# A change to a kernel

A Trainium2 kernel in Tile. Each change is traced through the code before it is run; then its result is given, and at the end why.

## The inputs

From the reference program:

~~~python
D_MODEL = 1024
BATCH = 1
SEQ = 1024
DEPTH = 1
DEC_BATCH = 8
DEC_SEQ = 1
PAST_LEN = 1024
PAGE_SIZE = 128
N_MEM = 256
NSA_HEADS = 8
NSA_KV_HEADS = 2
NSA_GROUP = NSA_HEADS // NSA_KV_HEADS
HEAD_DIM = 64
CMP_BLOCK = 32
CMP_STRIDE = 16
SEL_BLOCK = 64
SEL_TOP = 16
WINDOW = 512
Q_BLOCK = 128
N_KV_SLOTS = 4
FORCE_BONUS = 1e4
GLA_HEADS = 4
GLA_DK = 64
GLA_DV = 128
GLA_GATE_RANK = 16
GLA_GATE_TAU = 16.0
GLA_CHUNK = 64
X_HEADS = 4
X_HEAD_DIM = 128
N_BUCKETS = 32
MAX_DISTANCE = 128
D_FF = 2816
CONV_W = 3
N_BRANCH = 3
EPS = 1e-6
NEG_INF = -1e30
TINY = 1e-30
NSA_QW = NSA_HEADS * HEAD_DIM
NSA_KVW = 6 * NSA_KV_HEADS * HEAD_DIM
NSA_GW = 3 * NSA_HEADS
GLA_KW = GLA_HEADS * GLA_DK
GLA_VW = GLA_HEADS * GLA_DV
X_W = X_HEADS * X_HEAD_DIM
IN_SIZES = (NSA_QW, NSA_KVW, NSA_GW, GLA_KW, GLA_KW, GLA_VW, GLA_GATE_RANK, GLA_VW, X_W, N_BRANCH * D_MODEL)
D_IN = sum(IN_SIZES)
kernel_name = 'nsa_gla_memory_hybrid_step'
~~~

The reference program's inputs, by name, type and shape:

~~~text
x_prompt: float32 [1, 1024, 1024]
x_sample: float32 [8, 1, 1024]
cache_kv: float32 [80, 128, 4, 2, 64]
cache_win: float32 [8, 512, 2, 2, 64]
state_gla: float32 [8, 4, 64, 128]
state_conv: float32 [8, 2, 2816]
cache_mem: float32 [8, 256, 2, 4, 128]
page_table: int32 [8, 8]
mem_prompt: float32 [1, 256, 1024]
g_mix: float32 [1024]
w_in: float32 [1024, 6440]
g_nsa_q: float32 [64]
g_nsa_k: float32 [3, 64]
cmp_k_pe: float32 [32, 64]
cmp_k_w1: float32 [32, 64, 64]
cmp_k_w2: float32 [64, 64]
cmp_v_pe: float32 [32, 64]
cmp_v_w1: float32 [32, 64, 64]
cmp_v_w2: float32 [64, 64]
rel_bias: float32 [32, 8]
w_gla_gate: float32 [16, 256]
b_gla_gate: float32 [256]
g_gla_o: float32 [128]
g_mem: float32 [1024]
w_mem_kv: float32 [1024, 1024]
g_x_q: float32 [128]
g_x_k: float32 [128]
w_nsa_out: float32 [512, 1024]
w_gla_out: float32 [512, 1024]
w_x_out: float32 [512, 1024]
w_o: float32 [1024, 1024]
g_ffn: float32 [1024]
w_up: float32 [1024, 5632]
conv_w: float32 [3, 2816]
conv_b: float32 [2816]
w_down: float32 [2816, 1024]
~~~

## The kernel

This version passes the check below. Parts that the changes do not touch are left out, as marked.

~~~python
from contextlib import ExitStack
import numpy as np
import concourse.bass as bass
import concourse.tile as tile
from concourse import mybir
FT = mybir.dt.float32
FR = mybir.dt.float32r
I32 = mybir.dt.int32
AF = mybir.ActivationFunctionType
OP = mybir.AluOpType
AX = mybir.AxisListType
PSUM = bass.MemoryType.PSUM
DRAM = bass.MemoryType.DRAM
P = 128
D = 1024
S = 1024
NB = 8
NT = S + NB
CHS = ((0, 384), (384, 768), (768, NT))
CW = 384
T_NAT = 2
T_NSA = (1, 0, 1, 0)
T_DEC = (1, 1, 1, 1, 2)
T_X = 1
T_XD = 1
T_GLA = 2
EPS = 1e-6
NEG = -1e30
FF = 2816
FT_N = FF // P
XS = 128 ** -0.5
C_Q, C_KV, C_G, C_GQ, C_GK, C_GV, C_LR, C_R, C_XQ, C_M = (
    0, 512, 1280, 1304, 1560, 1816, 2328, 2344, 2856, 3368)
SW = 1602
W_SEL, W_WIN, W_CMP = 0, 1025, 1538
def _bucket(rel):
    n = np.maximum(rel, 0)
    nf = np.maximum(n, 1).astype(np.float32)
    large = 16 + (np.log(nf / np.float32(16)) / np.float32(np.log(8.0)) * np.float32(16)).astype(np.int32)
    return np.where(n < 16, n, np.minimum(large, 31))
def _onehot(rel, ok):
    rel = np.asarray(rel).reshape(-1)
    ok = np.broadcast_to(np.asarray(ok).reshape(-1), rel.shape)
    m = np.zeros((33, rel.size), np.float32)
    m[np.where(ok, _bucket(rel), 32), np.arange(rel.size)] = 1.0
    return m
def _const_tables():
# ... lines 48 to 80 left out
    wi = 8 * c8 + j8
# ... lines 82 to 93 left out
    oh = np.concatenate([dec, cx, near, far], 1)
    return big, off, oh
_BIG, _OFF, _OH = _const_tables()
O_CX, O_NEAR, O_FAR = SW, SW + 2032, SW + 2032 + 383
N_OH = _OH.shape[1]
def body(ctx, tc, A):
    nc = tc.nc
    V, SC, G, PE, SY = nc.vector, nc.scalar, nc.gpsimd, nc.tensor, nc.sync
    def pool(name, side=None):
        return tc.tile_pool(name=name, bufs=1, side=side, reuse_waits="tile")
    cp = ctx.enter_context(pool("cp"))
    wp = ctx.enter_context(pool("wp"))
    dp = ctx.enter_context(tc.tile_pool(name="dp", bufs=1, space=DRAM))
    pd = ctx.enter_context(tc.tile_pool(name="pd", bufs=2, space=PSUM))
    pt = ctx.enter_context(tc.tile_pool(name="pt", bufs=2, space=PSUM))
    ps = ctx.enter_context(tc.tile_pool(name="ps", bufs=3, space=PSUM))
    po = ctx.enter_context(tc.tile_pool(name="po", bufs=1, space=PSUM))
    def bank_d():
        return pd.tile([P, 512], FT, name="bd")
    def bank_t():
        return pt.tile([P, 512], FT, name="bt")
    def bank_s():
        return ps.tile([P, 512], FT, name="bs")
    def bank_o():
        return po.tile([P, 512], FT, name="bo")
    cb = cp.tile([P, _BIG.shape[1]], FT, name="cb")
    SY.dma_start(cb[:, :192], A["big"][:, :192])
    def C(name, rows=P):
        o, w = _OFF[name]
        return cb[:rows, o:o + w]
    ident = C("id")
    def tr(out, in_):
        k, m = in_.shape
        if m > 64:
            PE.transpose(out, in_, ident[:k, :k])
        else:
            PE.matmul(out, in_, ident[:k, :k], start=True, stop=True)
    flip = [0]
    def copy(out, in_):
        flip[0] ^= 1
        if flip[0]:
            SC.activation(out, in_, AF.Copy)
        else:
            V.tensor_copy(out, in_)
    def pcopy(out, in_):
        G.tensor_scalar(out, in_, 1.0, 0.0, op0=OP.mult, op1=OP.add)
    def rstd_of(pl, ss, n, dim):
        v = pl.tile([P, n], FT, name=f"rv{n}", bufs=2)
        r = pl.tile([P, n], FT, name=f"rr{n}", bufs=2)
        k = ss.shape[0]
        V.tensor_scalar(v[:k], ss, 1.0 / dim, EPS, op0=OP.mult, op1=OP.add)
        G.tensor_tensor(r[:k], v[:k], C("mhalf")[:k, :n], op=OP.pow)
        return r
    def split(hi, lo, src):
        SC.activation(hi, src, AF.Copy)
        V.tensor_tensor(lo, src, hi.bitcast(FT), op=OP.subtract)
    def weights(kt, fill):
        raw = wp.tile([P, 1024], FT, name="wraw", bufs=3)
        hi = wp.tile([P, 1024], FR, name="whi", bufs=2)
        lo = wp.tile([P, 1024], FR, name="wlo", bufs=2)
        fill(raw.rearrange("p (k m) -> p k m", m=P)[:, :kt])
        n = kt * P
        split(hi[:, :n], lo[:, :n], raw[:, :n])
        return hi.rearrange("p (k m) -> p k m", m=P), lo.rearrange("p (k m) -> p k m", m=P)
    def mm3(out, w, ah, al, kt):
        n, last = 0, 3 * kt - 1
        for k in range(kt):
            for a, b in ((w[0], ah), (w[0], al), (w[1], ah)):
                PE.matmul(out, a[:, k], b(k), start=n == 0, stop=n == last)
                n += 1
    def dense(kt, fill, ah, al, evac, chunks=(0, 1, 2), bank=None):
        w = weights(kt, fill)
        for c in chunks:
            c0, c1 = CHS[c]
            b = (bank or bank_d)()
            cs = slice(c0, c1)
            mm3(b[:, :c1 - c0], w, lambda k: ah(k)[:, cs], lambda k: al(k)[:, cs], kt)
            evac(c, cs, b[:, :c1 - c0])
    def dense_cm(jobs, ah, al):
        ws = [weights(8, fill) for fill, _ in jobs]
        for c, (c0, c1) in enumerate(CHS):
            for w, (_, evac) in zip(ws, jobs):
                b = bank_d()[:, :c1 - c0]
                mm3(b, w, lambda k: ah(k)[:, c0:c1], lambda k: al(k)[:, c0:c1], 8)
                evac(c, slice(c0, c1), b)
    def colfill(wap, c0):
        v = wap.rearrange("(k p) m -> p k m", p=P)
        return lambda raw: SY.dma_start(raw, v[:, :, c0:c0 + P])
    def bcast(pl, name, ap, n):
        t = pl.tile([P, n], FT, name=name)
        SY.dma_start(t, bass.AP(tensor=ap.tensor, offset=ap.offset, ap=[[0, P], [1, n]]))
        return t
    def norm_block(pl, xt, k, gb, hi, lo, t0):
        sq = pl.tile([P, D], FT, name="nsq", bufs=1)
        ss = pl.tile([P, 1], FT, name="nss", bufs=2)
        SC.activation(sq[:k], xt[:k], AF.Square, accum_out=ss[:k])
        r = rstd_of(pl, ss[:k], 1, D)
        xn = pl.tile([P, D], FT, name="nxn", bufs=2)
# ... lines 192 to 198 left out
    def rstd_heads(pl, tag, src, k, n, d):
        sq = pl.tile([P, n * d], FT, name=f"sq{tag}", bufs=2)
        SC.activation(sq[:k], src, AF.Square)
        ss = pl.tile([P, n], FT, name=f"ss{tag}", bufs=2)
        V.tensor_reduce(ss[:k], sq[:k].rearrange("p (a d) -> p a d", d=d), axis=AX.X, op=OP.add)
        return rstd_of(pl, ss[:k], n, d)
    gates = cp.tile([P, 9, 24], FT, name="gates")
    odec = cp.tile([P, 3, 4, NB], FT, name="odec")
    bfar = cp.tile([P, 8], FT, name="bfar")
    gqb = cp.tile([P, 64], FT, name="gqb")
    gkb = cp.tile([P, 3, 64], FT, name="gkb")
    pec = cp.tile([64, 2], FT, name="pec")
    gsm = cp.tile([P, 6, NB], FT, name="gsm")
    d_cx = dp.tile([8, 8, 2032], FT, name="d_cx")
    d_near = dp.tile([8, P, 383], FT, name="d_near")
    d_win = dp.tile([S, 256], FT, name="d_win")
    d_q = dp.tile([S, 512], FT, name="d_q")
    d_dec = dp.tile([NB, 1280], FT, name="d_dec")
    d_lr = dp.tile([16, NT], FT, name="d_lr")
    d_z = dp.tile([16 * P, NT], FT, name="d_z")
    d_g = dp.tile([24 * P, NT], FT, name="d_g")
    d_o = [dp.tile([512, S], FT, name=f"d_o{i}") for i in range(3)]
    d_v = dp.tile([NB, 512], FT, name="d_v")
    d_x1 = dp.tile([NT, D], FT, name="d_x1")
# ... lines 223 to 229 left out
    w_in = A["w_in"].rearrange("(k p) m -> p k m", p=P)
    hctx = ExitStack()
    hp = hctx.enter_context(pool("hp"))
    h_hi = hp.tile([P, 8, NT], FR, name="h_hi")
    h_lo = hp.tile([P, 8, NT], FR, name="h_lo")
    w1 = hp.tile([P, 2, 8, 2, 64], FT, name="w1")
    w2 = hp.tile([64, 2, 64], FT, name="w2")
    hh = lambda k: h_hi[:, k]
    hl = lambda k: h_lo[:, k]
    def fill_steps():
        def raw_copy(scale=1.0):
            return lambda o, b: SC.activation(o, b, AF.Copy, scale=scale)
        def silu2(o, b):
            SC.activation(o, b, AF.Tanh, scale=0.5)
            V.scalar_tensor_tensor(o, o, 1.0, b, op0=OP.add, op1=OP.mult)
        jobs = []
        row = 0
        for c0, n, fn in ((C_XQ, 4, raw_copy()), (C_GQ, 2, raw_copy(0.125)), (C_GK, 2, raw_copy()),
                          (C_GV, 4, raw_copy()), (C_R, 4, silu2)):
            for i in range(n):
                jobs.append((c0 + i * P, d_z, row, fn))
                row += 1
        for i in [br * 8 + m for br in (2, 1, 0) for m in range(8)]:
            jobs.append((C_M + i * P, d_g, i, lambda o, x: SC.activation(o, x, AF.Tanh, scale=0.5)))
        ws = weights(8, colfill(A["w_in"], jobs[0][0]))
        for n, (c0, dst, row, fn) in enumerate(jobs):
            w = ws
            if n + 1 < len(jobs):
                ws = weights(8, colfill(A["w_in"], jobs[n + 1][0]))
            for c, (t0, t1) in enumerate(CHS):
                b = bank_d()[:, :t1 - t0]
                mm3(b, w, lambda k: hh(k)[:, t0:t1], lambda k: hl(k)[:, t0:t1], 8)
                st = hp.tile([P, CW], FT, name="st", bufs=4)[:, :t1 - t0]
                fn(st, b)
                SY.dma_start(dst[row * P:(row + 1) * P, t0:t1], st)
                yield
    fg = fill_steps()
    def tick(n=1):
        for _ in range(n):
            next(fg, None)
    actx = ExitStack()
    ap_ = actx.enter_context(pool("ap"))
    kvT = [ap_.tile([P, NT], FT, name=f"kvT{i}") for i in range(6)]
    with pool("xp") as xp:
        gmix = bcast(xp, "gmix", A["g_mix"], D)
        for i in range(9):
            xt = xp.tile([P, D], FT, name="xt", bufs=3)
            k = P if i < 8 else NB
            SY.dma_start(xt[:k], xsrc[i] if i < 8 else xdec)
            norm_block(xp, xt, k, gmix, h_hi, h_lo, i * P)
    SY.dma_start(cb[:, 192:], A["big"][:, 192:])
    SY.dma_start(gqb, bass.AP(tensor=A["g_nsa_q"].tensor, offset=0, ap=[[0, P], [1, 64]]))
    V.tensor_scalar(gqb, gqb, 0.125, None, op0=OP.mult)
    SY.dma_start(gkb, bass.AP(tensor=A["g_nsa_k"].tensor, offset=0, ap=[[0, P], [64, 3], [1, 64]]))
    SY.dma_start(bfar, bass.AP(tensor=A["rel_bias"].tensor, offset=31 * 8, ap=[[0, P], [1, 8]]))
    with pool("bt") as bt_:
        oh = bt_.tile([33, N_OH - SW], FT, name="oh")
        SY.dma_start(oh, A["oh"][:, SW:])
        rb = bt_.tile([33, 8], FT, name="rb")
        V.memset(rb, NEG)
        SY.dma_start(rb[:32], A["rel_bias"])
        bv = bt_.tile([8, N_OH - SW], FT, name="bv")
# ... lines 292 to 299 left out
    def cmp_weights(pl):
        pn = pl.tile([32, P], FT, name="pen")
        for s, nm in enumerate("kv"):
            src = A[f"cmp_{nm}_w1"]
            for r in range(2):
                SY.dma_start(w1[:, s, :, r], bass.AP(tensor=src.tensor, offset=r * 65536,
                                                     ap=[[64, P], [8192, 8], [1, 64]]))
            SY.dma_start(w2[:, s], A[f"cmp_{nm}_w2"])
            SY.dma_start(pn[16 * s:16 * s + 16],
                         A[f"cmp_{nm}_pe"].rearrange("(a j) d -> a (j d)", j=2))
        V.tensor_scalar(w2, w2, 0.5, None, op0=OP.mult)
        b = bank_t()
        tr(b[:, :32], pn)
        pe = pl.tile([P, 32], FT, name="pe")
        V.tensor_copy(pe, b[:, :32])
        b = bank_s()
        for s in range(2):
            for r in range(2):
                for jp in range(8):
                    PE.matmul(b[:1, s * 64:(s + 1) * 64], pe[:, s * 16 + r * 8 + jp:s * 16 + r * 8 + jp + 1], w1[:, s, jp, r],
                              start=r == 0 and jp == 0, stop=r == 1 and jp == 7)
        pr = pl.tile([1, P], FT, name="per")
        V.tensor_copy(pr, b[:1, :P])
        b = bank_t()
        for s in range(2):
            tr(b[:64, s:s + 1], pr[:, s * 64:(s + 1) * 64])
        V.tensor_copy(pec, b[:64, :2])
    def mem_kv():
        with pool("xa") as xa:
            gxk = bcast(xa, "gxk", A["g_x_k"], P)
            gmem = bcast(xa, "gmem", A["g_mem"], D)
            mt_hi = xa.tile([P, 8, 256], FR, name="mt_hi")
            mt_lo = xa.tile([P, 8, 256], FR, name="mt_lo")
            mkv = xa.tile([P, 2, D], FT, name="mkv")
# ... lines 334 to 338 left out
            for half in range(2):
                mb = [bank_s(), bank_s()]
                for kk in range(4):
                    raw = wp.tile([P, 1024], FT, name="wraw", bufs=3)
                    hi = wp.tile([P, 1024], FR, name="whi", bufs=2)
                    lo = wp.tile([P, 1024], FR, name="wlo", bufs=2)
# ... lines 345 to 363 left out
    def kvjob(i):
        return colfill(A["w_in"], C_KV + i * P), lambda c, cs, b: SC.activation(kvT[i][:, cs], b, AF.Copy)
    dense_cm([kvjob(0), kvjob(1)], hh, hl)
    for i in range(2, 6):
        fill, evac = kvjob(i)
        dense(8, fill, hh, hl, evac)
    mem_kv()
    qT = [ap_.tile([P, NT], FT, name=f"qT{i}") for i in range(4)]
    for g in range(4):
        def qfill(raw, g=g):
            for kv in range(2):
                h = kv * 4 + g
                SY.dma_start(raw[:, :, kv * 64:kv * 64 + 64], w_in[:, :, h * 64:h * 64 + 64])
        dense(8, qfill, hh, hl, lambda c, cs, b, g=g: SC.activation(qT[g][:, cs], b, AF.Copy))
    smT = ap_.tile([P, NT], FT, name="smT")
    def small(raw):
        V.memset(raw, 0.0)
        SY.dma_start(raw[:, :, 0:24], w_in[:, :, C_G:C_G + 24])
        SY.dma_start(raw[:, :, 32:48], w_in[:, :, C_LR:C_LR + 16])
    dense(8, small, hh, hl, lambda c, cs, b: SC.activation(smT[:, cs], b, AF.Copy))
    SY.dma_start(d_lr, smT[32:48])
    atx = actx.enter_context(pool("at"))
    cmp_weights(atx)
    for i in range(9):
        k = P if i < 8 else NB
        ts = slice(i * P, i * P + k)
        tick(T_NAT)
        b1, b2 = bank_t(), bank_t()
        for s in range(6):
            dst = b1[:k, s * P:(s + 1) * P] if s < 4 else b2[:k, (s - 4) * P:(s - 3) * P]
            tr(dst, kvT[s][:, ts])
        sq = atx.tile([P, 256], FT, name="ksq", bufs=2)
        SC.activation(sq[:k, :128], b1[:k, 256:384], AF.Square)
        SC.activation(sq[:k, 128:], b2[:k, :128], AF.Square)
        ss = atx.tile([P, 4], FT, name="kss", bufs=2)
        V.tensor_reduce(ss[:k], sq[:k].rearrange("p (a d) -> p a d", d=64), axis=AX.X, op=OP.add)
        r = rstd_of(atx, ss[:k], 4, 64)
        row = atx.tile([P, 768], FT, name="krow", bufs=3)
# ... lines 402 to 423 left out
        qn = atx.tile([P, 512], FT, name="qn", bufs=3)
# ... lines 425 to 436 left out
    def compress(pl, X, k):
        hb = bank_s()
        hv = hb[:, :4 * k].rearrange("p (a c) -> p a c", c=k)
        for s in range(2):
            for kv in range(2):
                xT = pl.tile([P, 8, P], FT, name="xT", bufs=2)
                for jh in range(2):
                    Xs = X(s, kv, jh)
                    b = bank_t()
                    bvw = b[:, :4 * k].rearrange("p (a c) -> p a c", c=k)
                    for a in range(4):
                        tr(bvw[:, a], Xs[:k, a * P:(a + 1) * P])
                    copy(xT[:, 4 * jh:4 * jh + 4, :k], bvw)
                for jp in range(8):
                    PE.matmul(hv[:, 2 * s + kv], w1[:, s, jp].rearrange("p r e -> p (r e)"), xT[:, jp, :k],
                              start=jp == 0, stop=jp == 7)
        up = pl.tile([64, 4, P], FT, name="cup", bufs=1)
        hid = pl.tile([64, 4, P], FT, name="chid", bufs=1)
        SC.activation(up[:, :, :k], hv[64:128], AF.Copy)
        V.memset(hid[:, :, k - 1:k], 0.0)
        V.tensor_tensor(hid[:, :, :k - 1], hv[0:64, :, :k - 1], up[:, :, 1:k], op=OP.add)
        for s in range(2):
            V.tensor_scalar(hid[:, 2 * s:2 * s + 2, :k], hid[:, 2 * s:2 * s + 2, :k], pec[:, s:s + 1], None, op0=OP.add)
        hx, ux = hid[:, :, :k], up[:, :, :k]
        SC.activation(ux, hx, AF.Square)
        V.tensor_scalar(ux, ux, 0.044715, 1.0, op0=OP.mult, op1=OP.add)
        V.tensor_tensor(ux, ux, hx, op=OP.mult)
        SC.activation(ux, ux, AF.Tanh, scale=0.7978845608028654)
        V.scalar_tensor_tensor(hx, ux, 1.0, hx, op0=OP.add, op1=OP.mult)
        ob = bank_s()
        for s in range(2):
            for kv in range(2):
                o = (2 * s + kv) * 64
                PE.matmul(ob[:k, o:o + 64], hid[:, 2 * s + kv, :k], w2[:, s], start=True, stop=True)
        r = rstd_heads(pl, "c", ob[:k, :128], k, 2, 64)
        kc = pl.tile([P, 128], FT, name="kc", bufs=1)
        for kv in range(2):
            V.scalar_tensor_tensor(kc[:k, kv * 64:kv * 64 + 64], ob[:k, kv * 64:kv * 64 + 64], r[:k, kv:kv + 1],
                                   gkb[:k, 0], op0=OP.mult, op1=OP.mult)
        return kc, ob[:k, 128:256]
    def nsa():
        nctx = ExitStack()
        n0 = nctx.enter_context(pool("n0"))
        vc2 = n0.tile([P, 2, 128], FT, name="vc2")
        kcT = n0.tile([P, 2, 64], FR, name="kcT")
        kT = n0.tile([P, 2, 2, S], FR, name="kT")
        vS = n0.tile([P, 2, 8, 128], FT, name="vS")
        nb_ = n0.tile([P, 8, 256], FT, name="nb_")
        cbi = n0.tile([P, 8, 120], FT, name="cbi")
        ebi = n0.tile([P, 8, 128], FT, name="ebi")
        with pool("nk") as nk_:
            for i in range(8):
                kn = nk_.tile([P, 2, 128], FT, name="kn", bufs=2)
                SY.dma_start(kn[:, 0], o_rows[i * P:(i + 1) * P, 256:384])
                SY.dma_start(kn[:, 1], d_win[i * P:(i + 1) * P, 0:128])
                ks = nk_.tile([P, 4, 2, 64], FR, name="ks", bufs=2)
# ... lines 493 to 507 left out
            def mkX(s, kv, jh):
                X = nk_.tile([64, 512], FT, name="Xp", bufs=4)
                SY.dma_start(X.rearrange("c (j d) -> c j d", d=64), o_rows.rearrange("(c j) f -> c j f", j=16)[
                    :, 8 * jh:8 * jh + 8, s * 128 + kv * 64:s * 128 + kv * 64 + 64])
                return X
# ... lines 513 to 516 left out
            kcs = nk_.tile([64, 2, 2, 64], FR, name="kcs")
# ... lines 518 to 525 left out
        for qb in range(8):
            for gp in range(2):
                qn = npl.tile([P, 4, 2, 64], FT, name="aq", bufs=2)
# ... lines 529 to 531 left out
                g = nsa_group(npl, ring, qn, qb, gp, kT, kcT, vS, vc2, nb_, cbi, ebi)
                next(g)
                tick(T_NSA[0])
                if prev:
                    next(prev, None)
                tick(T_NSA[1])
                next(g)
                tick(T_NSA[2])
                next(g)
                tick(T_NSA[3])
                prev = g
        next(prev, None)
        nctx.close()
    def nsa_group(npl, ring, qn, qb, gp, kT, kcT, vS, vc2, nb_, cbi, ebi):
        qt = npl.tile([P, 2, 4, P], FR, name="qt", bufs=2)
# ... lines 547 to 550 left out
        mx = npl.tile([P, 4, 3], FT, name="mx", bufs=3)
        nm = npl.tile([P, 4, 3], FT, name="nm", bufs=3)
        sm = npl.tile([P, 4, 3], FT, name="sm", bufs=3)
        rs = npl.tile([P, 4, 3], FT, name="rs", bufs=3)
        pp = npl.tile([P, 4, 8], FT, name="pp", bufs=3)
        pc = npl.tile([P, 2, 2, 64], FT, name="pc", bufs=3)
# ... lines 557 to 583 left out
        def expo(i, br, t):
            SC.activation(t, t, AF.Exp, bias=nm[:, i, br:br + 1], accum_out=sm[:, i, br:br + 1])
        def weigh(b0, b1):
            V.reciprocal(rs[:, :, b0:b1], sm[:, :, b0:b1])
            rv = rs.rearrange("p (g k) x -> p g k x", g=2)[:, :, :, b0:b1]
            V.tensor_tensor(rv, rv, gv[:, :, :, b0:b1], op=OP.mult)
        def rescale(t, i, br):
            G.tensor_scalar(t, t, rs[:, i, br:br + 1], 1.0, op0=OP.mult, op1=OP.mult)
        def out_blocks(br, n, k0, tiles, first):
            for kb in range(n):
                b = bank_t()
                for i in range(4):
                    g2, kv = divmod(i, 2)
                    tr(b[:, (2 * kv + g2) * P:(2 * kv + g2 + 1) * P], tiles[i][:, kb * P:(kb + 1) * P])
                pT = npl.tile([P, 2, 256], FT, name="pT", bufs=3)
                copy(pT.rearrange("p k q -> p (k q)"), b)
                for kv in range(2):
                    PE.matmul(ob[kv * 64:kv * 64 + 64, :256], vS[:, br, k0 + kb, kv * 64:kv * 64 + 64], pT[:, kv],
                              start=first and kb == 0, stop=False)
        Ss, Sw = [], []
        nf = (nk - nn) * P
        for i in range(4):
            g2, kv = divmod(i, 2)
            h = kv * 4 + 2 * gp + g2
            t = ring.tile([P, nk * P], FT, name="s_s")
# ... lines 609 to 623 left out
        for i in range(4):
            g2, kv = divmod(i, 2)
            h = kv * 4 + 2 * gp + g2
            t = ring.tile([P, nw * P], FT, name="s_w")
# ... lines 628 to 655 left out
        pT = npl.tile([P, 2, 256], FT, name="pT", bufs=3)
# ... lines 657 to 662 left out
        ot = npl.tile([P, 256], FT, name="ot", bufs=2)
# ... lines 664 to 666 left out
    def nsa_decode(dn):
        dec = dn.tile([NB, 1280], FT, name="dec")
        SY.dma_start(dec, d_dec)
        kvd, qd = dec[:, :768], dec[:, 768:]
        pti = dn.tile([P, 4], I32, name="pti")
# ... lines 672 to 674 left out
        pf = dn.tile([P, 4], FT, name="pf")
        idx = dn.tile([P, 4], I32, name="idx")
# ... lines 677 to 679 left out
        R = 32
        rb = dn.tile([33, 4, 8], FT, name="rbd")
        V.memset(rb, NEG)
        SY.dma_start(rb[:32], bass.AP(tensor=A["rel_bias"].tensor, offset=0, ap=[[8, 32], [0, 4], [1, 8]]))
        bias = dn.tile([R, SW], FT, name="dbias")
        for c0 in range(0, SW, 256):
            w = min(256, SW - c0)
            ohd = dn.tile([33, 256], FT, name="ohd")
# ... lines 688 to 695 left out
        qz = dn.tile([P, 4, 2, R], FT, name="dqz")
# ... lines 697 to 702 left out
        knT = dn.tile([P, 2, NB], FT, name="knT")
# ... lines 704 to 709 left out
        for t in range(4):
            Gt = dn.tile([P, 16, 4, 128], FT, name="Gt")
            G.indirect_dma_start(out=Gt.rearrange("p j s f -> p (j s f)"), out_offset=None, in_=crow,
                                 in_offset=bass.IndirectOffsetOnAxis(ap=idx[:, t:t + 1], axis=0))
            Wt = dn.tile([P, 8, 2, 128], FT, name="Wt")
# ... lines 715 to 721 left out
            def mkX(s, kv, jh, Gt=Gt):
                X = dn.tile([P, 512], FT, name="Xd", bufs=2)
                pcopy(X.rearrange("p (j d) -> p j d", d=64), Gt[:, 8 * jh:8 * jh + 8, s, kv * 64:kv * 64 + 64])
                return X
            tick(T_DEC[0])
            kc, vps = compress(dn, mkX, P)
            tick(T_DEC[1])
            vc = dn.tile([P, 128], FT, name="vcd", bufs=2)
            SC.activation(vc, vps, AF.Copy)
            Sd = dn.tile([R, SW], FT, name="Sd")
# ... lines 732 to 734 left out
            for r0 in (0, 16):
                cols = [list(range(j, min(j + 4, 25))) for j in range(r0, min(r0 + 16, 25), 4)]
                KTs = []
                for js in cols:
# ... lines 739 to 741 left out
                    KT = dn.tile([P, 4, P], FT, name="KT", bufs=4)
# ... lines 743 to 760 left out
            tick(T_DEC[2])
            st = dn.tile([R, 4, 3], FT, name="dst_", bufs=2)
            mx, nm, sm, rr = (st[:, i] for i in range(4))
            def smax(br, o, w):
                V.tensor_scalar(nm[:, br:br + 1], mx[:, br:br + 1], -1.0, None, op0=OP.mult)
                SC.activation(Sd[:, o:o + w], Sd[:, o:o + w], AF.Exp, bias=nm[:, br:br + 1], accum_out=sm[:, br:br + 1])
            def biased(br, o, w):
                V.tensor_tensor_reduce(out=Sd[:, o:o + w], in0=Sd[:, o:o + w], in1=bias[:, o:o + w], scale=1.0,
                                       scalar=-3e38, op0=OP.add, op1=OP.max, accum_out=mx[:, br:br + 1])
            biased(2, W_CMP, 64)
            smax(2, W_CMP, 64)
            pcn = dn.tile([R, 64], FT, name="pcn")
# ... lines 773 to 776 left out
            pcT = dn.tile([64, R], FT, name="pcT")
# ... lines 778 to 780 left out
            imp = dn.tile([R, 17], FT, name="imp")
            V.tensor_copy(imp, b[:R, :17])
            b = bank_t()
            PE.matmul(b[:R, :17], C("gm", R)[:, :R], imp, start=True, stop=True)
            sc = dn.tile([R, 17], FT, name="sc")
            V.tensor_tensor(sc, b[:R, :17], C("forced", R), op=OP.add)
            mn = dn.tile([R, 2], FT, name="mn_")
            V.tensor_reduce(mn[:, 0:1], sc, axis=AX.X, op=OP.min)
            V.scalar_tensor_tensor(imp, sc, mn[:, 0:1], C("blk", R), op0=OP.is_equal, op1=OP.mult)
            V.tensor_reduce(mn[:, 1:2], imp, axis=AX.X, op=OP.max)
            V.tensor_scalar(sc, C("blk", R), mn[:, 1:2], NEG, op0=OP.is_equal, op1=OP.mult)
            tick(T_DEC[3])
            dm = dn.tile([R, 16, 4], FT, name="dmm")
# ... lines 794 to 798 left out
            V.tensor_tensor(s3, s3, dm.rearrange("p a b -> p (a b)")[:, None, :].to_broadcast([R, 16, 64]), op=OP.add)
            V.tensor_reduce(mx[:, 0:1], Sd[:, :1025], axis=AX.X, op=OP.max)
            smax(0, 0, 1025)
            b = bank_t()
            PE.matmul(b[:R, :24], C("ohb", NB)[:, 32 * t:32 * t + 32], gates[:NB, 8], start=True, stop=True)
            gt = dn.tile([R, 8, 3], FT, name="gtd")
            V.tensor_tensor(gt, b[:R, :24].rearrange("p (h x) -> p h x", x=3),
                            C("hm", R)[:, :, None].to_broadcast([R, 8, 3]), op=OP.mult)
            gr = dn.tile([R, 3], FT, name="grd")
# ... lines 808 to 810 left out
            g2 = dn.tile([R, 3, 2], FT, name="g2d")
            V.tensor_tensor(g2, gr[:, :, None].to_broadcast([R, 3, 2]), C("m2", R)[:, None, :].to_broadcast([R, 3, 2]),
                            op=OP.mult)
            tick(T_DEC[4])
            ob = bank_o()
            for j0 in range(0, 25, 4):
                n = min(4, 25 - j0)
                br = 0 if j0 < 16 else (1 if j0 < 24 else 2)
                pdp = dn.tile([R, 4, 2, 64], FT, name="pdp", bufs=2)
                for b2 in range(2):
# ... lines 821 to 825 left out
                pT = dn.tile([P, 4, R], FT, name="dpT", bufs=3)
# ... lines 827 to 831 left out
            od = dn.tile([P, P], FT, name="od")
# ... lines 833 to 837 left out
            pn = dn.tile([R, 2], FT, name="pn")
# ... lines 839 to 849 left out
    def xatt():
        with pool("xk") as xk:
            gxq = xk.tile([P, 1], FT, name="gxq")
            SY.dma_start(gxq, A["g_x_q"][:, None])
            V.tensor_scalar(gxq, gxq, XS, None, op0=OP.mult)
            mkv = xk.tile([P, 2, D], FT, name="mkv2")
            for i in range(2):
                SY.dma_start(mkv[:, i], o_mem[i])
            mk_hi = xk.tile([P, 4, 256], FR, name="mk_hi")
            mk_lo = xk.tile([P, 4, 256], FR, name="mk_lo")
            xqd = xk.tile([P, 4, NB], FT, name="xqd")
            xsd = xk.tile([P, 4, 32], FT, name="xsd")
# ... lines 862 to 868 left out
            with pool("xb") as xa:
                xq_hi = xa.tile([P, 4, S], FR, name="xq_hi")
                xq_lo = xa.tile([P, 4, S], FR, name="xq_lo")
                sb = bank_s()
                for h in range(4):
                    xq = xa.tile([P, NT], FT, name="xqr", bufs=2)
                    SY.dma_start(xq, d_z[h * P:(h + 1) * P])
                    xsq = xa.tile([P, NT], FT, name="xsq", bufs=2)
# ... lines 877 to 882 left out
                    for i in range(8):
                        PE.matmul(sb[:, h * 8 + i:h * 8 + i + 1], xsq[:, i * P:(i + 1) * P], C("one"),
                                  start=True, stop=True)
                    PE.matmul(sb[32 * h:32 * h + 32, 32:33], xsd[:, h], C("one"), start=True, stop=True)
                xr = rstd_of(xk, sb[:, :33], 33, P)
                for i in range(8):
                    tick(T_X)
                    pts = []
                    for hf in range(2):
                        b = bank_s()
                        for x in range(2):
                            h = 2 * hf + x
                            o = b[:, x * 256:(x + 1) * 256]
                            for n, (q_, k_) in enumerate(((xq_hi, mk_hi), (xq_hi, mk_lo), (xq_lo, mk_hi))):
                                PE.matmul(o, q_[:, h, i * P:(i + 1) * P], k_[:, h], start=n == 0, stop=n == 2)
                        mx = xa.tile([P, 2], FT, name="xmx", bufs=3)
                        V.tensor_reduce(mx, b.rearrange("p (x m) -> p x m", x=2), axis=AX.X, op=OP.max, negate=True)
                        nm = xa.tile([P, 2], FT, name="xnm", bufs=3)
                        V.tensor_tensor(nm, mx, xr[:, 0:32].rearrange("p (h i) -> p i h", h=4)[:, i, 2 * hf:2 * hf + 2],
                                        op=OP.mult)
                        pr = xa.tile([P, 2, 256], FT, name="xpr", bufs=4)
                        sm = xa.tile([P, 2], FT, name="xsm", bufs=3)
# ... lines 905 to 908 left out
                        rc = xa.tile([P, 2], FT, name="xrc", bufs=3)
# ... lines 910 to 916 left out
                        pT = xa.tile([P, 2, 2, P], FT, name="xpT", bufs=3)
# ... lines 918 to 924 left out
                    ot = xa.tile([P, 512], FT, name="xot", bufs=2)
# ... lines 926 to 928 left out
            with pool("xd") as xd:
                xm = C("xd").rearrange("p (b c) -> p b c", c=32)[:, None].to_broadcast([P, 4, NB, 32])
                qz = xd.tile([P, 4, NB, 32], FT, name="xqz")
                V.tensor_tensor(qz, xm, xqd[:, :, :, None].to_broadcast([P, 4, NB, 32]), op=OP.mult)
                vv = xd.tile([P, NB, 2, 512], FT, name="xvv")
                sb = bank_o()
                cm = A["cache_mem"].rearrange("b (m p) s h d -> b p m s (h d)", p=P)
                for b in range(NB):
                    tick(T_XD)
                    kk = xd.tile([P, 2, 512], FT, name="xkk", bufs=2)
                    SY.dma_start(kk, cm[b, :, :, 0])
                    SY.dma_start(vv[:, b], cm[b, :, :, 1])
                    kTt = xd.tile([P, 4, 2, P], FT, name="xkT", bufs=2)
# ... lines 942 to 949 left out
                mx = xd.tile([P, 1], FT, name="dmx")
                V.tensor_reduce(mx, sb[:, :256], axis=AX.X, op=OP.max, negate=True)
                V.tensor_tensor(mx, mx, xr[:, 32:33], op=OP.mult)
                pr = xd.tile([P, 256], FT, name="dpr")
                sm = xd.tile([P, 1], FT, name="dsm")
# ... lines 955 to 957 left out
                pz = xd.tile([P, 2, 4, NB, 32], FT, name="xpz")
# ... lines 959 to 969 left out
                on = xd.tile([P, P], FT, name="dxo")
# ... lines 971 to 974 left out
    def gla():
        with pool("gp") as gpl:
            go = gpl.tile([P, 1], FT, name="go")
            SY.dma_start(go, A["g_gla_o"][:, None])
            V.tensor_scalar(go, go, 0.5, None, op0=OP.mult)
            wg = gpl.tile([16, 256], FT, name="wg")
            SY.dma_start(wg, A["w_gla_gate"])
            bg = gpl.tile([P, 2], FT, name="bg")
            SY.dma_start(bg, A["b_gla_gate"].rearrange("(a p) -> p a", p=P))
            rT = gpl.tile([P, 4, NT], FT, name="rT")
            la = gpl.tile([P, 2, NT], FT, name="la")
            qg = gpl.tile([P, 2, NT], FT, name="qg")
            kg = gpl.tile([P, 2, NT], FT, name="kg")
# ... lines 988 to 1004 left out
            vn = gpl.tile([P, 8, 512], FT, name="vn")
            vdec = gpl.tile([P, 512], FT, name="gon", bufs=1)
            for i in range(4):
                SY.dma_start(rT[:, i], d_z[(12 + i) * P:(13 + i) * P])
                for t in range(2):
                    w = 512 + 8 * t
                    vT = gpl.tile([P, 520], FT, name="vT", bufs=1)
# ... lines 1012 to 1023 left out
            ones = gpl.tile([P, P], FT, name="ones")
            V.memset(ones, 1.0)
            Sst = gpl.tile([P, 2, P], FT, name="Sst")
            elast = gpl.tile([P, 2, 8], FT, name="elast")
# ... lines 1028 to 1033 left out
            for i in range(4):
                t = gpl.tile([P, 2, 320], FT, name=f"qz{i}_")
                V.memset(t, 0.0)
                qz_.append(t)
            for c in range(8):
                tick(T_GLA)
                ab = bank_s()
                ub = bank_o()
                kt_ = gpl.tile([P, 2, P], FT, name="kt_", bufs=2)
                for a in range(2):
# ... lines 1044 to 1046 left out
                    dm = gpl.tile([P, P], FT, name="dm", bufs=2)
# ... lines 1048 to 1050 left out
                    e1 = gpl.tile([P, 5, P], FT, name="e1", bufs=2)
# ... lines 1052 to 1055 left out
                    ngb = gpl.tile([P, 1], FT, name="ngb", bufs=2)
# ... lines 1057 to 1059 left out
                    w = gpl.tile([P, 3, P], FT, name="wq", bufs=2)
# ... lines 1061 to 1080 left out
                att = gpl.tile([P, 4, P], FT, name="att", bufs=2)
# ... lines 1082 to 1097 left out
                on = gpl.tile([P, 512], FT, name="gon", bufs=1)
# ... lines 1099 to 1103 left out
                of = gpl.tile([P, 4, P], FT, name="gof", bufs=1)
# ... lines 1105 to 1109 left out
        with pool("gdl") as gdl:
            go = gdl.tile([P, 1], FT, name="go2")
            SY.dma_start(go, A["g_gla_o"][:, None])
            V.tensor_scalar(go, go, 0.5, None, op0=OP.mult)
            rd = gdl.tile([P, 4, NB], FT, name="rd")
            SY.dma_start(rd, d_z[12 * P:16 * P].rearrange("(h p) t -> p h t", p=P)[:, :, S:])
            sd = gdl.tile([P, NB, 2, P], FT, name="sd")
            for a in range(2):
                SY.dma_start(sd[:, :, a], A["state_gla"].rearrange("b (a x) d e -> a (x d) b e", a=2)[a])
            ed = gdl.tile([P, 2, NB], FT, name="ed")
            SC.activation(ed, gsm[:, 0:2], AF.Exp)
            qz = gdl.tile([P, 2, NB, 32], FT, name="gqz")
# ... lines 1122 to 1129 left out
            for b in range(NB):
                vb = gdl.tile([P, 2, P], FT, name="vb", bufs=2)
# ... lines 1132 to 1145 left out
            on = gdl.tile([P, P], FT, name="don")
            V.tensor_scalar(on, ob[:, :P], r[:, 0:1], None, op0=OP.mult)
            tb = bank_t()
            tr(tb[:, :P], on)
            for h in range(4):
                src = tb[:, :P].rearrange("p (m x h) -> p x m h", m=4, h=4)[:, 0:2, :, h]
                V.scalar_tensor_tensor(odec[:, 1, h].rearrange("p (x m) -> p x m", x=2), src, go,
                                       rd[:, h].rearrange("p (x m) -> p x m", x=2), op0=OP.mult, op1=OP.mult)
    nsa()
    with pool("dn") as dn:
        nsa_decode(dn)
    xatt()
    gla()
    tick(1000)
    hctx.close()
    fq = ctx.enter_context(pool("fq"))
    m_hi = fq.tile([P, 8, NT], FR, name="m_hi")
    m_lo = fq.tile([P, 8, NT], FR, name="m_lo")
    with pool("mo", side="right") as mo:
        acc = mo.tile([P, 8, NT], FT, name="acc")
        for n, (br, wname) in enumerate(((2, "w_x_out"), (1, "w_gla_out"), (0, "w_nsa_out"))):
            o_hi, o_lo = [], []
            for h in range(4):
                of = mo.tile([P, NT], FT, name="of", bufs=2)
                SY.dma_start(of[:, :S], d_o[br][h * P:(h + 1) * P])
                V.tensor_copy(of[:, S:], odec[:, br, h])
                o_hi.append(mo.tile([P, NT], FR, name="o_hi", bufs=5))
                o_lo.append(mo.tile([P, NT], FR, name="o_lo", bufs=5))
                split(o_hi[h], o_lo[h], of)
            for m in range(8):
                tg = mo.tile([P, NT], FT, name="tg", bufs=2)
                SY.dma_start(tg, d_g[(br * 8 + m) * P:(br * 8 + m + 1) * P])
                def wfill(raw, m=m, br=br, wname=wname):
                    if br:
                        SY.dma_start(raw, A[wname].rearrange("(k p) m -> p k m", p=P)[:, :, m * P:(m + 1) * P])
                    else:
                        v = A[wname].rearrange("(k g d) m -> k d g m", k=2, d=64)
                        for kv in range(2):
                            SY.dma_start(raw[kv * 64:kv * 64 + 64], v[kv, :, :, m * P:(m + 1) * P])
                def mevac(c, cs, b, m=m, n=n, tg=tg):
                    if n == 0:
                        V.scalar_tensor_tensor(acc[:, m, cs], tg[:, cs], 1.0, b, op0=OP.add, op1=OP.mult)
                        return
                    tmp = mo.tile([P, CW], FT, name="mtmp", bufs=2)[:, :b.shape[-1]]
                    V.scalar_tensor_tensor(tmp, tg[:, cs], 1.0, b, op0=OP.add, op1=OP.mult)
                    G.tensor_tensor(acc[:, m, cs], acc[:, m, cs], tmp, op=OP.add)
                    if n == 2:
                        SC.activation(m_hi[:, m, cs], acc[:, m, cs], AF.Copy, scale=0.5)
                        V.scalar_tensor_tensor(m_lo[:, m, cs], acc[:, m, cs], 0.5, m_hi[:, m, cs].bitcast(FT),
                                               op0=OP.mult, op1=OP.subtract)
                dense(4, wfill, lambda k: o_hi[k], lambda k: o_lo[k], mevac)
    f_hi, f_lo = m_hi, m_lo
    with pool("wo", side="right") as wo:
        w_o = A["w_o"].rearrange("(k p) m -> k p m", p=P)
        oh_, ol_ = [], []
        for k in range(8):
            raw = wp.tile([P, 1024], FT, name="wraw", bufs=3)
            SY.dma_start(raw, w_o[k])
            oh_.append(wo.tile([P, D], FR, name=f"oh{k}"))
            ol_.append(wo.tile([P, D], FR, name=f"ol{k}"))
            split(oh_[k], ol_[k], raw)
        gffn = bcast(wo, "gffn", A["g_ffn"], D)
        for i in (8, 0, 1, 2, 3, 4, 5, 6, 7):
            k = P if i < 8 else NB
            ts = slice(i * P, i * P + k)
            xt = wo.tile([P, D], FT, name="x2", bufs=3)
# ... lines 1212 to 1223 left out
    cwt = fq.tile([P, 4, FT_N], FT, name="cwt")
    gl = fq.tile([P, FT_N, 10], FT, name="gl")
    scT = fq.tile([P, FT_N, 16], FT, name="scT")
    fp = ctx.enter_context(pool("fp"))
    with pool("fs", side="right") as fs:
        cwn = fs.tile([4 * FT_N, P], FT, name="cwn")
# ... lines 1230 to 1235 left out
        for f0 in range(0, FT_N, 8):
            n = min(8, FT_N - f0)
            scn = fs.tile([16, 8 * P], FT, name="scn")
# ... lines 1239 to 1246 left out
    yacc = fp.tile([P, 8, NT], FT, name="yacc")
    GW = 2 + S + 24
    fh = lambda k: f_hi[:, k]
    fl = lambda k: f_lo[:, k]
    for gi, grp in enumerate(groups):
        ats = []
        for f in grp:
            gx_ = fp.tile([P, GW], FT, name="gx_", bufs=2)
# ... lines 1255 to 1257 left out
            def gevac(c, cs, b, gx_=gx_, dv=dv):
                n = b.shape[-1] - (NB if c == 2 else 0)
                SC.activation(gx_[:, 2 + cs.start:2 + cs.start + n], b[:, :n], AF.Copy)
                if c == 2:
                    V.tensor_copy(dv[:, :, 2], b[:, n:])
# ... lines 1263 to 1265 left out
            cv = fp.tile([P, GW], FT, name="cv", bufs=2)
# ... lines 1267 to 1271 left out
            a_hi = fp.tile([P, NT], FR, name="a_hi", bufs=5)
            a_lo = fp.tile([P, NT], FR, name="a_lo", bufs=5)
            cvd = cv[:, 2 + S:2 + S + 24].rearrange("p (b x) -> p b x", x=3)[:, :, 0]
            def uevac(c, cs, b, cv=cv, cvd=cvd, a_hi=a_hi, a_lo=a_lo):
                w = b.shape[-1]
                n = w - (NB if c == 2 else 0)
                t = fp.tile([P, CW], FT, name="au", bufs=2)
                V.tensor_tensor(t[:, :n], cv[:, cs.start:cs.start + n], b[:, :n], op=OP.mult)
                if c == 2:
                    V.tensor_tensor(t[:, n:w], cvd, b[:, n:], op=OP.mult)
                split(a_hi[:, cs], a_lo[:, cs], t[:, :w])
            dense(8, colfill(A["w_up"], f * P), fh, fl, uevac)
            ats.append((a_hi, a_lo))
        last = gi == len(groups) - 1
        def devac(m, c, cs, b, gi=gi):
            if gi == 0:
                SC.activation(yacc[:, m, cs], b, AF.Copy)
            else:
                V.tensor_tensor(yacc[:, m, cs], yacc[:, m, cs], b, op=OP.add)
# ... lines 1291 to 1298 left out
        for k in range(2):
            raw = wp.tile([P, 1024], FT, name="wraw", bufs=3)
            hi = wp.tile([P, 1024], FR, name="whi", bufs=2)
            lo = wp.tile([P, 1024], FR, name="wlo", bufs=2)
# ... lines 1303 to 1305 left out
        for f0, fn_ in ((0, 12), (12, 10)):
            b = bank_t()
            tr(b[:fn_ * 10, :P], gl[:, f0:f0 + fn_].rearrange("p f t -> p (f t)"))
            go_ = fp.tile([P, P], FT, name="go_", bufs=2)
# ... lines 1310 to 1314 left out
        for c, (c0, c1) in enumerate(CHS):
# ... lines 1316 to 1325 left out
            for i in ((0, 1, 2), (3, 4, 5), (6, 7, 8))[c]:
                k = P if i < 8 else NB
                xt = fp.tile([P, D], FT, name="xo", bufs=2)
                SY.dma_start(xt[:k], d_x1[i * P:i * P + k])
                for hf in range(2):
                    b = bank_t()
                    for a in range(4):
                        tr(b[:k, a * P:(a + 1) * P], yacc[:, 4 * hf + a, i * P:i * P + k])
                    V.tensor_tensor(xt[:k, hf * 512:(hf + 1) * 512], xt[:k, hf * 512:(hf + 1) * 512], b[:k], op=OP.add)
                if i < 8:
                    SY.dma_start(A["y_p"].rearrange("b (i p) d -> (b i) p d", p=P)[i], xt)
                else:
                    SY.dma_start(A["y_s"].rearrange("b t d -> (b t) d"), xt[:k])
_INS = ["x_prompt", "x_sample", "cache_kv", "cache_win", "state_gla", "state_conv", "cache_mem", "page_table",
        "mem_prompt", "g_mix", "w_in", "g_nsa_q", "g_nsa_k", "cmp_k_pe", "cmp_k_w1", "cmp_k_w2", "cmp_v_pe",
        "cmp_v_w1", "cmp_v_w2", "rel_bias", "w_gla_gate", "b_gla_gate", "g_gla_o", "g_mem", "w_mem_kv", "g_x_q",
        "g_x_k", "w_nsa_out", "w_gla_out", "w_x_out", "w_o", "g_ffn", "w_up", "conv_w", "conv_b", "w_down"]
_OUTS = [("y_p", (1, 1024, 1024)), ("y_s", (8, 1, 1024)), ("rows_p", (1, 1024, 4, 2, 64)),
# ... lines 1344 to 1346 left out
def build(inputs):
    import concourse.bacc as bacc
    nc = bacc.Bacc("TRN2", target_bir_lowering=False, num_devices=1)
    arrays = {n: np.ascontiguousarray(inputs[n]) for n in _INS}
    arrays["big"], arrays["oh"] = _BIG, _OH
    A = {}
    for n, a in arrays.items():
        A[n] = nc.dram_tensor(f"in_{n}", a.shape, mybir.dt.from_np(a.dtype), kind="ExternalInput").ap()
    for n, shape in _OUTS:
        A[n] = nc.dram_tensor(f"out_{n}", shape, FT, kind="ExternalOutput").ap()
    with tile.TileContext(nc) as tc:
        with ExitStack() as ctx:
            body(ctx, tc, A)
    return nc, {f"in_{n}": a for n, a in arrays.items()}
def kernel(**inputs):
    from concourse.bass_utils import run_bass_kernel_spmd
    nc, arrays = build(inputs)
    r = run_bass_kernel_spmd(nc, [arrays], core_ids=[0])
    return tuple(r.results[0][f"out_{n}"] for n, _ in _OUTS)
~~~

## The check

Each version is built for the chip and then run in the instruction-level simulator with its race detector on. The run must end, and the outputs must be finite and agree with the reference within bounds. A version can fail by a data race, a semaphore race, a deadlock, NaN or inf, wrong values, a read of memory that it has not written, or a refusal by the build. The simulator fills memory that was never written with NaN and refuses most reads of bytes that still belong to an earlier tile. Tile gives a tile its slot at its first write; tiles of one tag take their slots in the order in which the code first writes them, while other ready work may be reordered; a deadlock over slots is found when the kernel is built. The race detector takes semaphore waits and drains, with what follows from them, as order. Queue order serves between TensorE's matmuls and transposes, except in the row-tile case below; on another engine it does not order a compute instruction's write after an earlier compute instruction's read, whatever the distance. It also counts as data races, when nothing orders them, two engines on one PSUM bank and 32-partition quadrant, reads included; two matmuls from different row tiles of one tiling mode into one bank and quadrant; and two Pool instructions in which different Q7 cores both read or both write the same 16 partitions, the cores being counted from each operand's start partition. A wait on an engine's compute instruction covers its earlier compute instructions. Most reads of SBUF or PSUM bytes last written under another tensor's name are refused, padding included.

## Change 1, to the kernel above

~~~diff
--- before.py
+++ after.py
@@ -18,12 +18,7 @@
 NT = S + NB
 CHS = ((0, 384), (384, 768), (768, NT))
 CW = 384
-T_NAT = 2
-T_NSA = (1, 0, 1, 0)
-T_DEC = (1, 1, 1, 1, 2)
-T_X = 1
-T_XD = 1
-T_GLA = 2
+FILL = {}
 EPS = 1e-6
 NEG = -1e30
 FF = 2816
@@ -98,7 +93,29 @@
 N_OH = _OH.shape[1]
 def body(ctx, tc, A):
     nc = tc.nc
-    V, SC, G, PE, SY = nc.vector, nc.scalar, nc.gpsimd, nc.tensor, nc.sync
+    V, SC, G, TE, SY = nc.vector, nc.scalar, nc.gpsimd, nc.tensor, nc.sync
+    pace = dict(on=False, at=0, done=0)
+    def pinned(ins):
+        if pace["on"]:
+            tc.keep_in_program_order(ins)
+        return ins
+    def filled():
+        if pace["on"]:
+            tick(FILL.get(pace["at"], 0))
+            pace["at"] += 1
+    class PE:
+        @staticmethod
+        def matmul(out, lhsT, rhs, start, stop):
+            filled()
+            i = pinned(TE.matmul(out, lhsT, rhs, start=start, stop=stop))
+            if pace["on"]:
+                _LOG.append(i.ins.name)
+        @staticmethod
+        def transpose(out, in_, idn):
+            filled()
+            i = pinned(TE.transpose(out, in_, idn))
+            if pace["on"]:
+                _LOG.append(i.ins.name)
     def pool(name, side=None):
         return tc.tile_pool(name=name, bufs=1, side=side, reuse_waits="tile")
     cp = ctx.enter_context(pool("cp"))
@@ -254,19 +271,28 @@
         ws = weights(8, colfill(A["w_in"], jobs[0][0]))
         for n, (c0, dst, row, fn) in enumerate(jobs):
             w = ws
-            if n + 1 < len(jobs):
-                ws = weights(8, colfill(A["w_in"], jobs[n + 1][0]))
             for c, (t0, t1) in enumerate(CHS):
                 b = bank_d()[:, :t1 - t0]
-                mm3(b, w, lambda k: hh(k)[:, t0:t1], lambda k: hl(k)[:, t0:t1], 8)
+                for k in range(8):
+                    for x, (wi, act) in enumerate(((0, h_hi), (0, h_lo), (1, h_hi))):
+                        last = k == 7 and x == 2
+                        pinned(TE.matmul(b, w[wi][:, k], act[:, k, t0:t1], start=k == 0 and x == 0, stop=last))
+                        if not last:
+                            yield 1
+                if c == 0 and n + 1 < len(jobs):
+                    ws = weights(8, colfill(A["w_in"], jobs[n + 1][0]))
                 st = hp.tile([P, CW], FT, name="st", bufs=4)[:, :t1 - t0]
                 fn(st, b)
                 SY.dma_start(dst[row * P:(row + 1) * P, t0:t1], st)
-                yield
+                yield 1
     fg = fill_steps()
-    def tick(n=1):
+    def tick(n):
         for _ in range(n):
-            next(fg, None)
+            if next(fg, None) is None:
+                return
+            pace["done"] += 1
+    def need(tiles):
+        tick(max(0, tiles * 72 - pace["done"]))
     actx = ExitStack()
     ap_ = actx.enter_context(pool("ap"))
     kvT = [ap_.tile([P, NT], FT, name=f"kvT{i}") for i in range(6)]
@@ -382,12 +408,12 @@
         SY.dma_start(raw[:, :, 32:48], w_in[:, :, C_LR:C_LR + 16])
     dense(8, small, hh, hl, lambda c, cs, b: SC.activation(smT[:, cs], b, AF.Copy))
     SY.dma_start(d_lr, smT[32:48])
+    pace["on"] = True
     atx = actx.enter_context(pool("at"))
     cmp_weights(atx)
     for i in range(9):
         k = P if i < 8 else NB
         ts = slice(i * P, i * P + k)
-        tick(T_NAT)
         b1, b2 = bank_t(), bank_t()
         for s in range(6):
             dst = b1[:k, s * P:(s + 1) * P] if s < 4 else b2[:k, (s - 4) * P:(s - 3) * P]
@@ -531,14 +557,10 @@
                         "p (a d) -> p a d", d=64))
                 g = nsa_group(npl, ring, qn, qb, gp, kT, kcT, vS, vc2, nb_, cbi, ebi)
                 next(g)
-                tick(T_NSA[0])
                 if prev:
                     next(prev, None)
-                tick(T_NSA[1])
                 next(g)
-                tick(T_NSA[2])
                 next(g)
-                tick(T_NSA[3])
                 prev = g
         next(prev, None)
         nctx.close()
@@ -723,9 +745,7 @@
                 X = dn.tile([P, 512], FT, name="Xd", bufs=2)
                 pcopy(X.rearrange("p (j d) -> p j d", d=64), Gt[:, 8 * jh:8 * jh + 8, s, kv * 64:kv * 64 + 64])
                 return X
-            tick(T_DEC[0])
             kc, vps = compress(dn, mkX, P)
-            tick(T_DEC[1])
             vc = dn.tile([P, 128], FT, name="vcd", bufs=2)
             SC.activation(vc, vps, AF.Copy)
             Sd = dn.tile([R, SW], FT, name="Sd")
@@ -758,7 +778,6 @@
                               start=b2 == 0, stop=b2 == 1)
             V.tensor_copy(Sd[:, 1024:1025], sb[:R, 0:1])
             V.tensor_copy(Sd[:, 1537:1538], sb[:R, 1:2])
-            tick(T_DEC[2])
             st = dn.tile([R, 4, 3], FT, name="dst_", bufs=2)
             mx, nm, sm, rr = (st[:, i] for i in range(4))
             def smax(br, o, w):
@@ -789,7 +808,6 @@
             V.scalar_tensor_tensor(imp, sc, mn[:, 0:1], C("blk", R), op0=OP.is_equal, op1=OP.mult)
             V.tensor_reduce(mn[:, 1:2], imp, axis=AX.X, op=OP.max)
             V.tensor_scalar(sc, C("blk", R), mn[:, 1:2], NEG, op0=OP.is_equal, op1=OP.mult)
-            tick(T_DEC[3])
             dm = dn.tile([R, 16, 4], FT, name="dmm")
             V.tensor_copy(dm, sc[:, :16, None].to_broadcast([R, 16, 4]))
             biased(1, W_WIN, 513)
@@ -811,7 +829,6 @@
             g2 = dn.tile([R, 3, 2], FT, name="g2d")
             V.tensor_tensor(g2, gr[:, :, None].to_broadcast([R, 3, 2]), C("m2", R)[:, None, :].to_broadcast([R, 3, 2]),
                             op=OP.mult)
-            tick(T_DEC[4])
             ob = bank_o()
             for j0 in range(0, 25, 4):
                 n = min(4, 25 - j0)
@@ -886,7 +903,6 @@
                     PE.matmul(sb[32 * h:32 * h + 32, 32:33], xsd[:, h], C("one"), start=True, stop=True)
                 xr = rstd_of(xk, sb[:, :33], 33, P)
                 for i in range(8):
-                    tick(T_X)
                     pts = []
                     for hf in range(2):
                         b = bank_s()
@@ -934,7 +950,6 @@
                 sb = bank_o()
                 cm = A["cache_mem"].rearrange("b (m p) s h d -> b p m s (h d)", p=P)
                 for b in range(NB):
-                    tick(T_XD)
                     kk = xd.tile([P, 2, 512], FT, name="xkk", bufs=2)
                     SY.dma_start(kk, cm[b, :, :, 0])
                     SY.dma_start(vv[:, b], cm[b, :, :, 1])
@@ -1036,7 +1051,6 @@
                 V.memset(t, 0.0)
                 qz_.append(t)
             for c in range(8):
-                tick(T_GLA)
                 ab = bank_s()
                 ub = bank_o()
                 kt_ = gpl.tile([P, 2, P], FT, name="kt_", bufs=2)
@@ -1154,9 +1168,12 @@
     nsa()
     with pool("dn") as dn:
         nsa_decode(dn)
+    need(4)
     xatt()
+    need(16)
     gla()
-    tick(1000)
+    need(38)
+    pace["on"] = False
     hctx.close()
     fq = ctx.enter_context(pool("fq"))
     m_hi = fq.tile([P, 8, NT], FR, name="m_hi")
@@ -1312,6 +1329,11 @@
                 cs = slice((f0 + f) * P, (f0 + f + 1) * P)
                 SY.dma_start(A["conv_p"].rearrange("b t f -> (b t) f")[:, cs], go_[f * 10:f * 10 + 2])
                 SY.dma_start(A["conv_s"][:, 1, cs], go_[f * 10 + 2:f * 10 + 10])
+        xl = fq.tile([P, 8, NT], FR, name="m_hi").bitcast(FT)
+        xe = fq.tile([P, 8, NT], FR, name="m_lo").bitcast(FT)
+        for i in range(8):
+            SY.dma_start(xl[:, i, :D], d_x1[i * P:(i + 1) * P])
+        SY.dma_start(xe[:NB, 0, :D], d_x1[S:])
         for c, (c0, c1) in enumerate(CHS):
             cs = slice(c0, c1)
             for m in range(8):
@@ -1325,8 +1347,7 @@
                 devac(m, c, cs, b)
             for i in ((0, 1, 2), (3, 4, 5), (6, 7, 8))[c]:
                 k = P if i < 8 else NB
-                xt = fp.tile([P, D], FT, name="xo", bufs=2)
-                SY.dma_start(xt[:k], d_x1[i * P:i * P + k])
+                xt = xl[:, i, :D] if i < 8 else xe[:, 0, :D]
                 for hf in range(2):
                     b = bank_t()
                     for a in range(4):
@@ -1336,6 +1357,7 @@
                     SY.dma_start(A["y_p"].rearrange("b (i p) d -> (b i) p d", p=P)[i], xt)
                 else:
                     SY.dma_start(A["y_s"].rearrange("b t d -> (b t) d"), xt[:k])
+_LOG = []
 _INS = ["x_prompt", "x_sample", "cache_kv", "cache_win", "state_gla", "state_conv", "cache_mem", "page_table",
         "mem_prompt", "g_mix", "w_in", "g_nsa_q", "g_nsa_k", "cmp_k_pe", "cmp_k_w1", "cmp_k_w2", "cmp_v_pe",
         "cmp_v_w1", "cmp_v_w2", "rel_bias", "w_gla_gate", "b_gla_gate", "g_gla_o", "g_mem", "w_mem_kv", "g_x_q",
~~~

### Trace

1. The hunks, in order.
   - Constants: the `T_*` pace constants go; `FILL = {}` arrives.
   - `body`: `nc.tensor` becomes `TE`. A wrapper class `PE` calls `filled()`, issues, pins and logs. `pace` holds `on`, `at` and `done`.
   - `fill_steps`: `mm3` is unrolled, with a yield after each matmul. The prefetch of `ws` moves behind chunk 0. Tags: `bd`, `wraw`, `whi`, `wlo`, `st`. DRAM: `d_z`, `d_g`.
   - `tick` counts steps; `need(tiles)` is new.
   - `pace["on"] = True` is set before `cmp_weights`; every `tick(T_*)` is removed.
   - Driver: `need(4)`, `need(16)`, `need(38)`, then pace off, in place of `tick(1000)`.
   - Tail: `xo` tiles are replaced by `xl` and `xe` in `fq` tags `m_hi` and `m_lo`, loaded from `d_x1`.
   - `_LOG = []` at module level.

2. Wrapper. Is every call legal for the new signatures? The printed calls pass three positional operands plus keyword `start` and `stop`, and transposes pass three positionals. `filled` names `tick`, which is bound before any call is made with pace on. `_LOG` is a module global, bound before `body` runs. `tc.keep_in_program_order` is not described in what is printed, so nothing rests on it. Keeping TensorE in code order adds no backward dependency by itself.

3. Does `filled` ever advance the generator? `FILL` is empty, so `FILL.get(pace["at"], 0)` is 0 for every index and `tick(0)` loops zero times. The generator therefore advances only through `need`. It calls `TE.matmul` directly, so it cannot re-enter itself either.

4. Steps per tile. Each chunk has 8 × 3 = 24 matmuls. The first 23 yield after issue; the last falls through to `fn`, the store and the final `yield 1`. That is 24 yields per chunk and 72 per tile, matching `tiles * 72`. The yielded value is 1, so `next(fg, None) is None` is true only on exhaustion. Tick 1 runs matmul k=0, x=0 with start true. Tick 24 runs matmul k=7, x=2 with stop true, plus evacuation and store. Tick 72 ends chunk 2 with its store. A `need` boundary thus falls on a finished tile, with no accumulation left open.

5. Accumulation and weights. The order of the three products is the same as in `mm3`: hi·hi, hi·lo, lo·hi. One start opens a bank, so the bank's bits are cleared before its first overwrite, as the Trainium skill's PSUM page requires. Could the moved prefetch overwrite live weights? `whi` and `wlo` have 2 buffers: while tile n runs, `w` holds one pair and the prefetch takes the other, whose last readers were tile n−1's matmuls. Those precede it in code, and the tile release orders the write. No fault there.

6. Consumers of `d_z`. Jobs are 4 + 2 + 2 + 4 + 4 = 16, rows 0 to 15. `xatt` reads `d_z[h * P:(h + 1) * P]` for h 0 to 3, rows 0 to 3; `need(4)` makes 288 steps, which store exactly those. `gla` reads `d_z[(12 + i) * P:...]`, up to row 15; `need(16)` brings `done` to 1152, covering jobs 0 to 15. Both are met. The removed ticks carried no waits of their own, only issue points.

7. Consumers of `d_g`. After the first 16, the list adds `for br in (2, 1, 0) for m in range(8)`, 24 more, for a total of 40 jobs. `need(38)` raises `done` to 38 × 72 = 2736, while the whole generator has 40 × 72 = 2880 yields. Where are the remaining 144 steps run? The old `tick(1000)` drained everything; it is gone. After `need(38)` come `pace["on"] = False` and `hctx.close()`, and no later printed line calls `tick` or `need`. With `FILL` empty nothing ran early, and even early steps would have counted in `done`, leaving the target at 38 tiles.

8. Which rows are missing? Jobs 16 to 23 are br 2, 24 to 31 are br 1, 32 to 39 are br 0 with m = 0 to 7. Jobs 38 and 39 are br 0, m = 6 and 7, so i = 6 and 7: `d_g` rows 768 to 1023. Job 37 only prefetches weights for job 38; those are never multiplied or stored.

9. Are those rows read? In the `mo` block, `for n, (br, wname)` has (0, "w_nsa_out") as its third trip. `for m in range(8)` does `SY.dma_start(tg, d_g[(br * 8 + m) * P:(br * 8 + m + 1) * P])`. At m = 6 this is `d_g[768:896]` and at m = 7 `d_g[896:1024]`, all NT columns. No instruction has written them. `d_g` has its own name in the one-buffer DRAM pool and other rows are written, so the tile exists and the build has writers for it. The unwritten bytes hold NaN in the simulator. They enter `tg`; `mevac` computes `(tg + 1) * b` into `tmp`, and GpSimd adds `tmp` into `acc[:, 6]` and `acc[:, 7]`. `m_hi` and `m_lo` become NaN there. The product with `w_o` contracts over all eight k, so the NaN reaches every element of its result, then `d_x1` and the outputs.

10. The tail. `xl` and `xe` take the slots of `m_hi` and `m_lo` after the last reads through `fh` and `fl`, all earlier in code, by `uevac`'s dense and the gate pass; release orders the load. Shapes: [128, 8, 1032] sliced to 1024 columns, same 4-byte element. `xe[:NB, 0, :D]` is written in 8 rows and read in 8 rows. The bytes are written under the new tile before the in-place add reads them, and the output DMA reads afterwards. `xl` row blocks 0 to 7 cover i below 8 and `xe` covers i = 8. Space falls by the `xo` tag. Sound as far as printed.

11. Weighing. The unrolled accumulation, weight slots and tail reuse close. The shortfall of two tiles is independent of schedule: `need(38)` against 40 jobs leaves `d_g` rows 768 to 1023 unwritten, and the third merge trip reads them. The cause is an unwritten DRAM region, but a DMA copies it and the visible symptom is the NaN that the first vector operation on `tg` meets. A report naming the unwritten read itself is the alternative. The forecast is that NaN turns up in the merge and in the outputs.

Verdict before the run: it produces NaN or inf (chance of passing: 4 in 100).

### Result

The version produced NaN or inf.

~~~text
NonfiniteError: d_g_91 has 132096 nan elements, 100%
~~~

## Trying a fix

Steps 7 to 9 found this fault. The 132096 NaN elements of `d_g_91` are one read of 128 × 1032, a whole block from rows 768 to 1023. `need(38)` must become `need(40)`, before `hctx.close()` frees `h_hi` and `h_lo`.

~~~diff
--- before.py
+++ after.py
@@ -1173,5 +1173,5 @@
     need(16)
     gla()
-    need(38)
+    need(40)
     pace["on"] = False
     hctx.close()
~~~

`need(40)` asks for 2880 steps, exactly the generator's 40 × 72 yields, so all 24 blocks of `d_g` are stored before the merge. The last two tiles reuse the same tags, and no space is added. The remaining risk is the tail, which the first run may not have reached: `xl` and `xe` in the slots of `m_hi` and `m_lo`. Its printed order looks sound, so a pass is expected. Chance of passing: 88 in 100.

The patched version passed the check.

The pass confirms the cause: two more tiles before `hctx.close()` cure the fault, with no added order beyond those tiles' own. Nothing of the change is given up; `FILL` stays empty, so the fill still runs in bursts at the `need` calls. Draining the generator after `need(38)`, before `hctx.close()`, would serve too. The tail and the unrolled accumulation passed only as parts of the whole, and the patched version was not run on a chip.

## Why change 1 failed

The deciding rule is in the code and the check: memory must be written before it is read. The earlier kernel was protected by `tick(1000)`, ample for its 40 × 3 = 120 steps.

A chip would be harmed too (not run): those gate blocks are never computed, so whatever bytes lie there scale the NSA branch.

The trace in hindsight. Step 7 decided it; steps 8 and 9 named the rows and the reader correctly. Step 11 is false in "the visible symptom is the NaN that the first vector operation on `tg` meets": the message names `d_g_91`, the source of the DMA, so the report came at the load, before any operation on `tg`. The spread into `acc`, `d_x1` and the outputs in step 9 was not shown by the run.

The other counts hold: 24 yields a chunk, 288 steps for `need(4)`, 1152 for `need(16)`. The first failure left the tail reuse of `m_hi` and `m_lo` in step 10 open; the patched version kept that tail and passed, which agrees with the step's reading.

To carry over. When a final drain of a work generator is replaced by a counted target, count the jobs in its list against that target and look for the reader of the last jobs' stores.
